# A change to a kernel

A Trainium2 kernel in raw Bass. Each change is traced through the code before it is run; then its result is given, and at the end why.

## The inputs

From the reference program:

~~~python
D_MODEL = 1024
BATCH = 1
SEQ = 256
DEPTH = 2
HEAD_DIM = 64
MIX_WIDTH = D_MODEL
N_HEADS_A = (MIX_WIDTH // 2) // (2 * HEAD_DIM)
DV_A = 2 * HEAD_DIM
N_HEADS_B = (MIX_WIDTH // 2) // HEAD_DIM
DILATED_PATTERNS = ((128, 1), (512, 4), (2048, 16))
N_HEADS_C = (MIX_WIDTH // 2) // HEAD_DIM
MOBA_BLOCK = 256
MOBA_TOPK = 3
MOBA_Q_CHUNK = 16
N_HEADS_D = (MIX_WIDTH // 2) // HEAD_DIM
FORGET_BIAS_INIT = 4.0
Q_BLOCK = 128
NUM_BUCKETS = 32
MAX_DISTANCE = 128
N_BIAS_HEADS = max(N_HEADS_A + N_HEADS_B, N_HEADS_C)
D_FF = -(-8 * D_MODEL // (3 * 256)) * 256
LN_EPS = 1e-5
DEEPNORM_ALPHA = (2 * DEPTH) ** 0.25
DEEPNORM_BETA = (8 * DEPTH) ** -0.25
ATTN_SCALE = HEAD_DIM ** -0.5
AB_SIZES = [N_HEADS_A * 2 * HEAD_DIM, N_HEADS_A * 2 * HEAD_DIM, N_HEADS_A * DV_A,
            N_HEADS_B * HEAD_DIM, N_HEADS_B * HEAD_DIM, N_HEADS_B * HEAD_DIM]
CD_SIZES = [N_HEADS_C * HEAD_DIM] * 3 + [N_HEADS_D * HEAD_DIM] * 3 + [N_HEADS_D]
IN_AB = sum(AB_SIZES)
def setup_inputs(seed=0):
    out = dict(first_inputs(seed))
    for name, value in second_inputs(seed + 1).items():
        if name != "x":
            out[name + "_2"] = value
    return out
def setup_inputs(seed=0):
    import zlib
    import numpy as np
    out = dict(_drawn_inputs(seed))
    spreads = {}
    factors = {'b_ada': 2.987,
     'diff_subln_g': 8.0,
     'forget_b': 24.696,
     'ssd_conv_b_2': 3.359,
     's5_a_re_2': 64.0,
     's5_b_re_2': 2.892,
     's5_b_im_2': 2.887,
     's5_c_re_2': 2.883,
     's5_c_im_2': 2.886,
     's5_b_glu_2': 8.0,
     'attn_q_norm_2': 8.0,
     'attn_k_norm_2': 8.0,
     'attn_rel_bias_2': 8.0,
     'pool_scale_2': 3.12}
    for name, (base, spread) in spreads.items():
        noise = np.random.default_rng([zlib.crc32(name.encode()), seed]).standard_normal(out[name].shape)
        drawn = base * np.exp(spread * noise) if base else spread * noise
        out[name] = jnp.asarray(drawn.astype(out[name].dtype))
    for name, factor in factors.items():
        out[name] = (out[name] * factor).astype(out[name].dtype)
    return out
~~~

## The kernel

This version passes the check below. Parts that the changes do not touch are left out, as marked.

~~~python
from contextlib import ExitStack
import numpy as np
import concourse.bass as bass
from concourse import mybir
F32 = mybir.dt.float32
F32R = mybir.dt.float32r
BF16 = mybir.dt.bfloat16
ACT = mybir.ActivationFunctionType
ALU = mybir.AluOpType
AX = mybir.AxisListType
P = 128
T = 256
TT = T // P
D = 1024
KC = D // P
FF = 2816
UC = 256
FC = FF // UC
# ... lines 19 to 30 left out
_PHASES = [("ab", 12), ("o_ab", 4), ("ff0", 33), ("cd", 12), ("o_cd", 4), ("ff1", 33), ("f1a", 33), ("even", 8),
# ... lines 32 to 38 left out
TR = {n: i for i, n in enumerate(["ab", "o_ab", "ff0", "cd", "o_cd", "ff1", "f1a", "even", "o_even", "f2a", "f1b",
                                  "odd", "o_odd", "f2b"])}
SUMS = {n: i for i, n in enumerate(["o_ab", "ff0", "o_cd", "ff1", "f1a", "o_even", "f2a", "f1b", "o_odd", "f2b"])}
FFN = {n: i for i, n in enumerate(["ff0", "ff1", "f1a", "f2a", "f1b", "f2b"])}
# ... lines 43 to 68 left out
def build_program(nc, a, out):
    ctx = ExitStack()
    with ctx:
# ... lines 72 to 127 left out
        gate1 = sb("gate1", [P, 2, D])
        pW = {"ab": (gate1[:, 1, 0:512], gate1[:, 1, 512:768]), "cd": (carve(late, 4096, 512), carve(late, 4608, 256)),
              "odd": (carve(late, 4096, 512), carve(late, 4608, 256))}
        ada_b = carve(late, 9216, 2, 512)
        first_b = gate1[:].rearrange("p a (b c) -> p (a b) c", c=512)
# ... lines 133 to 138 left out
        ada_out = [sem(f"ada_out{i}") for i in range(2)]
# ... lines 140 to 167 left out
        ffn_w = {
            "ff0": (a["w_ffn_in"][0], 0, a["w_ffn_in"][0], FF, a["w_ffn_out"][0]),
            "ff1": (a["w_ffn_in"][1], 0, a["w_ffn_in"][1], FF, a["w_ffn_out"][1]),
# ... lines 171 to 178 left out
        def blocks(z):
            return z.rearrange("p (b t) -> p b t", t=P)
        def backwards(z):
            return blocks(z)[:, :, ::-1]
        def toep_tile(row, heads):
            return bass.AP(toep, row * TOEP, [[1, P], [TOEP, heads], [1, T]])
        HEADS = {
            "ab": [(h, 64 * m, 128 * h, 128, h, 128 * h) for h in range(4) for m in range(2)]
            + [(4 + b // 2, 64 * (b % 2), 512 + 64 * b, 64, 4 + b, 512 + 64 * b) for b in range(8)],
            "cd": [(h // 2, 64 * (h % 2), 64 * h, 64, h, 64 * h) for h in range(8)]
            + [(4 + h // 2, 64 * (h % 2), 512 + 64 * h, 64, None, 512 + 64 * h) for h in range(8)],
            "odd": [(h // 2, 64 * (h % 2), 64 * h, 64, h, 64 * h) for h in range(8)],
        }
        PAIR0 = {"ab": 0, "cd": 8, "odd": 16}
        def copies(name, p):
            return {"ab": p if p <= 4 else 2 * p - 4, "cd": 12 + 2 * p, "odd": 28 + 2 * p}[name]
        def shared_values(name, p):
            return name == "ab" and p < 4
        LEAD, STEPS = 36, 13
        PARKED = {"ab": {4: 2}, "cd": {p: p for p in range(5)}, "odd": {0: 0}}
        TURN_BANK = {n: (0, 1, 2, 3) if n in ("ff0", "ff1") else (2, 3, 6, 7) if n == "f2a" else (4, 6, 5, 7) if n in FFN
                     else (4, 5, 6, 7) for n in TR}
        GU_BANK, ACT_BANK = (4, 5), 6
        SUM_BANK = {n: (4, 5, 6, 7) if n in ("o_ab", "o_cd") else (0, 1, 4, 5) if n == "o_even" else (0, 1, 2, 3) for n in SUMS}
        O_BANK = (4, 5, 0, 1)
        BUSY = {"ff0": (4, 5), "cd": (12, 5), "ff1": (4, 5), "f1a": (4, 5), "even": (0, 6)}
        BUSY_BANK = {n: 4 if n in ("ff0", "ff1") else 0 for n in TR}
# ... lines 206 to 215 stand in the diff
        ones_col = ones[:, 0:1]
        mx = carve(small, 0, 3, 2)
        sums = carve(small, 8, 4, 2)
        rs = carve(small, 16, 4, 2)
        stat = carve(small, 24, 2, 16)
        mv = carve(small, 56, 2, 2)
        std = carve(small, 60, 2)
        rstd = carve(small, 62, 2)
        lam = carve(small, 64, 8)
        hstat = carve(small, 72, 2, 16)
        hstd = carve(small, 104, 2, 16)
        eps_ln = small[:, 136:137]
        eps_rms = small[:, 137:138]
        neg_lam = small[:, 138:139]
        neg_mean = small[:, 450:451]
        ccol = carve(small, 140, 2, 16)
        a8 = small[0:8, 172:175]
        dsk = carve(small, 176, 8)
        lamrow = small[0:1, 192:448]
        xss = carve(small, 448, 2)
        junk = carve(mix, 3072, D)
        ROW = {"even": 0, "odd": 1}
        SET = 6144
        rows = mix[0:NCOL, SET:SET + P]
        rowC = mix[0:48, SET + 128:SET + 256]
        onehot = mix[0:NUM_BUCKETS, SET + 256:SET + 640]
        addc = mix[0:20, SET + 640:SET + 1024]
# ... lines 243 to 268 left out
        ML = gate1[:].rearrange("p a (n c) -> p (a n) c", c=P)
# ... lines 270 to 296 left out
        T32_ODD = {"ab": 0, "ff0": 2, "cd": 6, "ff1": 8, "f1a": 12, "even": 16}
        LN_TR = {0: "ff0", 1: "cd", 2: "ff1", 3: "f1a"}
# ... lines 299 to 977 left out
        def _(sp):
# ... lines 979 to 983 left out
            def qkv(name, w):
                n0 = START[name]
                with sp.Fori(0, 2) as m:
                    with sp.Fori(0, 2) as j:
# ... lines 988 to 995 left out
            def ffn(name):
# ... lines 997 to 1006 left out
                with sp.Fori(1, FC - 1) as i:
# ... lines 1008 to 1033 left out
            ffn("ff1")
# ... lines 1035 to 1048 left out
        def _(pool):
# ... lines 1050 to 1052 left out
            def ada(l, slot, c0, used):
                pool.wait_ge(ada_step[slot], used)
                pool.dma_start(ada_b[0:1, slot, :], a["b_ada"][l:l + 1, bass.ds(c0, 512)]).then_inc(ada_full[slot], 16)
                pool.dma_start(ada_raw[:, slot, :].rearrange("p (k c) -> p k c", k=KC),
                               a["w_ada"][l][:, bass.ds(c0, 512)].rearrange("(k p) c -> p k c", p=P))\
                    .then_inc(ada_full[slot], 16)
# ... lines 1059 to 1063 left out
            load(lamrow, a["diff_lambda"].rearrange("o a d -> o (a d)"))
            load(a8[:, 0:1], a["forget_b"].rearrange("o h -> h o"))
            load(a8[:, 1:2], a["ssd_dt_bias_2"].rearrange("o h -> h o"))
            load(a8[:, 2:3], a["ssd_a_log_2"].rearrange("o h -> h o"))
            load(dsk, a["ssd_d_2"].to_broadcast([P, 8]))
            load(poolc[:], a["k_pool"].to_broadcast([P, 64]))
            load(lower[:], a["k_lower"])
            load(upper[:], a["k_upper"])
            load(wsmall[:, 0], a["w_in_cd"][0][:, 3072:3080].rearrange("(k p) c -> p k c", p=P), ev("narrow_in"))
            load(wsmall[:, 1], a["even_w_in_2"][0][:, 1536:1544].rearrange("(k p) c -> p k c", p=P), ev("narrow_in"))
            pool.wait_ge(ev("toep_rows"), 2)
            pool.dma_start(toep.ap()[0:20, :], toepA).then_inc(toep_out, 16)
            pool.dma_start(toep.ap()[20:28, :], toepE).then_inc(toep_out, 16)
            pool.wait_ge(toep_out, 32)
            pool.wait_ge(ev("cols_tr"), 1)
            pool.dma_start(bias[:, 0:12, :], toep_tile(0, 12)).then_inc(toep_in, 16)
            pool.wait_ge(ada_step[1], 16)
            pool.wait_ge(unit_used, USED0 + 1)
            ada(0, 1, 3072, 16)
            pool.wait_ge(unit_used, USED0 + 2)
            ada(0, 0, 2048, 16)
            ada(0, 1, 3584, 24)
            ada(0, 0, 2560, 24)
            ada(0, 1, 4096, 32)
            ada(0, 1, 4608, 40)
            def load_ln(l, n):
                pool.dma_start(lnv[:, 0, :], a["ln_g"][l, n:n + 1, :].to_broadcast([P, D])).then_inc(ln_loaded, 16)
                pool.dma_start(lnv[:, 1, :], a["ln_b"][l, n:n + 1, :].to_broadcast([P, D])).then_inc(ln_loaded, 16)
# ... lines 1092 to 1097 stand in the diff
                    with pool.Fori(0, 2) as m:
                        with pool.Fori(0, 4) as j:
                            ada(1, 1, m * 3072 + j * 512, (m * 4 + j) * 8 + 48)
                    ada(0, 0, 5632, 40)
# ... lines 1102 to 1110 stand in the diff
            pool.memset(Cpad[:], 0.0).then_inc(ev("cpad_zero"), 1)
            pool.wait_ge(ev("cpad_zero"), 1)
            for ri, c in enumerate(("s5_c_re_2", "s5_c_im_2")):
                for g in range(8):
                    load(Cpad[16 * g:16 * g + 16, ri, :, 64 * (g % 2):64 * (g % 2) + 64],
                         a[c][0].rearrange("(m g) i p -> g i m p", g=8)[g], ev("s5_in"))
            def complex_mul(dst, u, w, tmp):
                step(pool.tensor_tensor(tmp[0], u[0], w[0], ALU.mult))
                step(pool.tensor_tensor(tmp[1], u[1], w[1], ALU.mult))
                step(pool.tensor_tensor(dst[0], tmp[0], tmp[1], ALU.subtract))
                step(pool.tensor_tensor(tmp[0], u[0], w[1], ALU.mult))
                step(pool.tensor_tensor(tmp[1], u[1], w[0], ALU.mult))
                step(pool.tensor_tensor(dst[1], tmp[0], tmp[1], ALU.add))
            pool.wait_ge(diag_ready, 2 * RMS["f1a"] + 2)
            for n in range(0, 16, 4):
                step(pool.memset(SD[:, 0, n:n + 4, :], 0.0))
                step(pool.memset(SD[:, 1, n:n + 4, :], 0.0))
                step(pool.memset(ML[:, n:n + 4, :], 0.0))
            for q in range(4):
                r = slice(32 * q, 32 * q + 32)
                step(pool.tensor_copy(idq[r, :], ident[r, r]))
            tmp16 = s5c[:, 14, :], s5c[:, 15, :]
            co, si, mag = s5c[:, 0, :], s5c[:, 1, :], s5c[:, 4, :]
            step(pool.tensor_tensor(power(1)[0], mag, co, ALU.mult))
            step(pool.tensor_tensor(power(1)[1], mag, si, ALU.mult))
            complex_mul(power(2), power(1), power(1), tmp16)
            complex_mul(power(3), power(2), power(1), tmp16)
# ... lines 1138 to 1206 left out
        def _(act_e):
# ... lines 1208 to 1217 left out
            def ada_evac(slot, cnt, gdst=None, cdst=None, b=None):
                act_e.wait_ge(ada_mm[slot], cnt + 2)
                if gdst is not None:
                    A(gdst, bank[b or 7][:], ACT.Copy, bias=1.0).then_inc(ada_out[slot], 1)
                else:
                    A(cdst, bank[b or (0, 3)[slot]][:, 0:4], ACT.Copy).then_inc(ada_out[slot], 1)
# ... lines 1224 to 1275 left out
            def mixer(name, o, l):
                n0, G0 = START[name], PAIR0[name]
                def evacuate(it, u):
# ... lines 1279 to 1283 left out
                    elif u == 1:
# ... lines 1285 to 1298 left out
                def ada_done(slot, cnt, b):
                    if slot == 0:
                        half, m = (cnt - 2) % 2, (cnt - 2) // 2 % 2
                        ada_evac(0, cnt, gdst=gate1[:, m, 512 * half:512 * half + 512], b=b)
                    else:
                        ada_evac(1, cnt, cdst=adaC[:, 0, 4 * cnt + 8:4 * cnt + 12], b=b)
# ... lines 1305 to 1308 left out
                for s in range(STEPS):
# ... lines 1310 to 1316 left out
                    elif p >= 1:
                        pair_out(name, p - 1, 3)
                    if s in ADA_DONE[l]:
                        ada_done(*ADA_DONE[l][s], 7)
                    if l == 1 and s == 0:
                        act_e.wait_ge(ev("x_done"), 4)
                    elif l == 1 and s == 2:
                        step(A(s5c[:, 6, :], colC[:, 32:48], ACT.Exp))
                        A(small[0:8, 175:176], a8[:, 2:3], ACT.Exp).then_inc(ev("s5_dt"), 1)
                        act_e.wait_ge(ev("fd_abs"), 1)
                        step(A(F8[0], F8[0], ACT.Exp))
                        A(F8[0], F8[0], ACT.Ln, bias=1.0).then_inc(ev("fd_ln"), 1)
                    elif l == 1 and s == 4:
                        act_e.wait_ge(ev("fd_cum"), 1)
                        A(head_pick, ident[0:8, 0:8], ACT.Copy, scale=-1.0)
                        A(F8H[:, 0:128], F8[3][:, 0:128], ACT.Copy)
                        A(F8H[:, 128:384], F8[3], ACT.Copy).then_inc(ev("forget_hi"), 1)
                    elif l == 1 and s == 6:
                        act_e.wait_ge(ev("s5_angle"), 1)
                        A(s5c[:, 4, :], s5c[:, 7, :], ACT.Exp).then_inc(ev("s5_sin"), 1)
                    if l == 0 and s == 10:
                        act_e.wait_ge(ev("sub_var"), 1)
                        A(hstd[:, 0, 0:8], hstat[:, 0, 0:8], ACT.Sqrt, bias=eps_ln, scale=1.0 / P).then_inc(ev("sub_std"), 1)
                    if s % 4 != 1 and s < 12:
                        u = 3 * (s // 4) + (2, None, 3, 4)[s % 4]
                        evacuate(u // 3, u % 3)
                        split_py(n0 + u + 3)
                act_e.wait_ge(unit_used, n0 + 11 + USED0 + 1)
                if l == 0:
                    upper_turned(1)
                else:
                    act_e.wait_ge(o_done, G0 + 4)
                    upper_parked(0, 2, True)
                evacuate(3, 2)
                if l == 1:
                    upper_parked(2, 2, True)
# ... lines 1353 to 1359 stand in the diff
                pair_probs(name, 7)
                pair_direct(name, 6, 6, 3).then_inc(oh_ready, 1)
# ... lines 1362 to 1368 stand in the diff
                def silu(i, tt):
                    if tt == 0:
                        act_e.wait_ge(gu_ready, i + (f + 1))
                    else:
                        act_e.wait_ge(unit_used, i * 3 + (n0 + USED0 + 1) if not isinstance(i, int) or i else n0 + USED0 + 2)
                    if name in RFFN and isinstance(i, int) and i == 0:
                        act_e.wait_ge(diag_ready, 2 * RMS[name] + tt + 1)
                    A(sil[:, tt, :], bank[GU_BANK[tt]][:, 0:UC], ACT.Silu, scale=rstd[:, tt:tt + 1] if name in RFFN else 1.0)\
                        .then_inc(sil_done, 1)
                def hidden(i, dst):
                    act_e.wait_ge(act_tr, i + (f + 1))
                    A(dst, bank[ACT_BANK][:].rearrange("p (a t) -> p a t", a=2), ACT.Copy).then_inc(act_hi, 1)
                silu(0, 0)
                split_py(n0 + 3)
                silu(0, 1)
                split_py(n0 + 4)
                hidden(0, aH[:])
                if name == "ff1":
                    A(s5c[:, 9, :], s5c[:, 8, :], ACT.Sin, scale=0.5).then_inc(ev("s5_sin"), 1)
                    A(s5c[:, 1, :], s5c[:, 8, :], ACT.Sin).then_inc(ev("s5_sin"), 1)
                def body(i, drive=None):
                    n = i * 3 + (n0 + 2)
                    split((n0 + 2) % RING, n, i + ((n0 + 2) // RING + 1))
                    if drive:
                        drive(0)
                    silu(i, 0)
                    if drive:
                        drive(1)
                    silu(i, 1)
                    split((n0 + 3) % RING, n + 1, i + ((n0 + 3) // RING + 1))
                    if drive:
                        drive(2)
                    hidden(i, aH[:])
                    split((n0 + 4) % RING, n + 2, i + ((n0 + 4) // RING + 1))
                if with_ada:
                    with act_e.Fori(0, 2) as m:
                        with act_e.Fori(0, 4) as j:
                            b = m * 4 + j
                            body(b + 1)
# ... lines 1408 to 1413 stand in the diff
                    output_weights()
                    body(FC - 2, drive_weights)
                    drive_weights(3)
                    drive_weights(4)
                else:
                    with act_e.Fori(1, FC - 1) as i:
                        body(i)
                split_py(n0 + 32)
                if name == "f1a":
                    drive_weights(5)
                silu(FC - 1, 0)
# ... lines 1425 to 1432 stand in the diff
                hidden(FC - 1, hH[:, 0:2, :])
                sqrt_table()
            def output_weights():
                for ri in range(2):
                    act_e.wait_ge(ev("s5_tr"), ri + 1)
                    A(CT0[:, ri], bank[7][:].rearrange("p (n c) -> p n c", n=16), ACT.Copy, scale=(1.0, -1.0)[ri])\
                        .then_inc(ev("s5_bc"), 1)
                act_e.wait_ge(ev("sd_ready"), 1)
                for ri in range(2):
                    last = A(SD3[:, ri], SD[:, ri, :, 96:P], ACT.Copy)
                last.then_inc(ev("sd3"), 1)
            def drive_weights(r):
                act_e.wait_ge(ev("sd3"), 1)
                act_e.wait_ge(ev("sd_tr"), r + 1)
                at = 4 * (r % 4)
                A(SD[:, r // 4, at:at + 4, :], bank[7][:].rearrange("p (n c) -> p n c", c=P), ACT.Copy)\
                    .then_inc(ev("sd_out"), 1)
            def sqrt_table():
                step(A(small[:, 139:140], eps_ln, ACT.Sqrt))
            def root(e, tt):
                act_e.wait_ge(var_ready, 2 * e + tt + 1)
                if tt == 0:
                    step(A(nat[:, 0, :], x[:, 0, :], ACT.Identity, accum_out=mv[:, 0, 0:1]))
                    step(A(neg_mean, mv[:, 0, 0:1], ACT.Copy, scale=-1.0 / D))
                    step(A(nat[:, 0, :], x[:, 0, :], ACT.Square, bias=neg_mean, accum_out=mv[:, 0, 1:2]))
                A(std[:, tt:tt + 1], mv[:, tt, 1:2], ACT.Sqrt, bias=eps_ln, scale=(1.0 / D, 1.0)[tt]).then_inc(std_ready, 1)
            def normed_piece(name, e, tt, half):
# ... lines 1460 to 1526 left out
            def first_ada(b):
                ada_evac(b % 2, b // 2, cdst=adaC[:, 0, 4 * b:4 * b + 4])
# ... lines 1529 to 1541 left out
            for l, (p, o, f) in enumerate((("ab", "o_ab", "ff0"), ("cd", "o_cd", "ff1"))):
# ... lines 1543 to 1548 left out
                ffn(f, with_ada=(l == 0))
# ... lines 1550 to 1572 left out
        def _(dve):
# ... lines 1574 to 1582 left out
            def ada(slot, cnt, first=None):
                if first is None:
                    dve.wait_ge(ada_full[slot], cnt * 32 - 32)
                dve.wait_ge(ada_mm[slot], cnt + 1)
                acc = ada_acc[:, slot, :]
                rows_b = ada_b[:, slot, :] if first is None else first_b[:, first, :]
                for k in range(KC):
                    if first is not None and k % (KC // 2) == 0:
                        dve.wait_ge(ev(f"ada_in{first}{2 * k // KC}"), 16)
                    src = ada_raw[:, slot, 512 * k:512 * k + 512] if first is None else first_raw[first][2 * k // KC][:, k % (KC // 2), :]
                    if k:
                        dve.wait_ge(ada_step[slot], cnt * 8 + k)
                    STT(acc, src, silc[:, k:k + 1], rows_b if k == 0 else acc, ALU.mult, ALU.add)\
                        .then_inc(ada_step[slot], 1)
# ... lines 1597 to 1610 left out
            def transposed(name, scale=None, offset=None, whole=True, groups=4, direct=False):
# ... lines 1612 to 1625 left out
                for g in range(groups):
# ... lines 1627 to 1630 left out
                    for c in (2 * g, 2 * g + 1):
# ... lines 1632 to 1635 left out
                        elif sc is not None:
# ... lines 1637 to 1676 left out
            def mixer(name, o, l):
# ... lines 1678 to 1688 left out
                def forget(s):
# ... lines 1690 to 1697 left out
                    elif s == 3:
# ... lines 1699 to 1702 left out
                    elif s == 4:
                        s5_angle()
                    elif s == 5:
# ... lines 1706 to 1710 left out
                for s in range(STEPS):
# ... lines 1712 to 1725 left out
                    elif l == 0 and s == 11:
# ... lines 1727 to 1737 left out
                    if s % 4 and s < 12:
                        split_py(n0 + 3 * (s // 4) + (None, 5, 6, 7)[s % 4])
                pair_normalise(name, 6)
                if l == 0:
                    lower_turned(1)
                else:
                    for g in range(2):
                        lower_parked(4 * TR[o] + g, 2 * g, 2, 2 * g).then_inc(tl_ready, 1)
                lower_parked(4 * TR[o] + 2, 4, 1, PARKED[name][4])
                lower_direct(5, 3).then_inc(tl_ready, 1)
                dve.wait_ge(tl_ready, 4 * TR[o] + 3)
                dve.sem_inc(o_done, 1)
                split_py(n0 + 14)
                ada_pieces(14)
                pair_maxima(name, 7, (0, 1))
                split_py(n0 + 15)
                pair_normalise(name, 7)
                dve.wait_ge(oh_ready, l + 1)
                lower_direct(6, 3).then_inc(o_done, 1)
                ada_pieces(15)
                dve.wait_ge(th_ready, 4 * TR[o] + 4)
                lower_direct(7, 3).then_inc(tl_ready, 1)
                ada_pieces(16)
                split_py(n0 + 16)
                if l == 0:
                    dve.wait_ge(ada_out[1], 7)
                    join(0, 0, 16)
# ... lines 1765 to 1771 stand in the diff
                    dve.wait_ge(sil_done, i * 2 + (2 * f + tt + 1))
                    up = bank[GU_BANK[tt]][:, UC:2 * UC]
                    if name in RFFN:
                        STT(act[:, tt, :], up, rstd[:, tt:tt + 1], sil[:, tt, :], ALU.mult, ALU.mult).then_inc(act_mul, 1)
                    else:
                        TTn(act[:, tt, :], up, sil[:, tt, :], ALU.mult).then_inc(act_mul, 1)
                def hidden(i, high, low):
                    dve.wait_ge(act_hi, i + (f + 1))
                    TTn(low, bank[ACT_BANK][:].rearrange("p (a t) -> p a t", a=2), high.bitcast(F32), ALU.subtract).then_inc(act_lo, 1)
                product(0, 0)
                split_py(n0 + 3)
                product(0, 1)
                split_py(n0 + 4)
                hidden(0, aH[:], aL[:])
                def body(i):
                    n = i * 3 + (n0 + 2)
                    split((n0 + 2) % RING, n)
                    product(i, 0)
                    product(i, 1)
                    split((n0 + 3) % RING, n + 1)
                    hidden(i, aH[:], aL[:])
                    split((n0 + 4) % RING, n + 2)
                if with_ada:
                    with dve.Fori(0, 2) as m:
                        with dve.Fori(0, 4) as j:
                            b = m * 4 + j
                            ada(1, b + 6)
                            body(b + 1)
# ... lines 1800 to 1805 stand in the diff
                if name == "ff1":
                    s5_factors()
                split_py(n0 + 32)
                product(FC - 1, 0)
                product(FC - 1, 1)
                hidden(FC - 1, hH[:, 0:2, :], hL[:, 0:2, :])
                split_py(n0 + 33)
            def y_in(tt, h, name):
                if (tt, h) != (1, 1):
                    dve.wait_ge(y_part, 3 * SUMS[name] + 2 * tt + h + 1)
                else:
                    dve.wait_ge(unit_used, START[name] + (33 if name in FFN else 4) + USED0)
            def layer_norm(e, gate, y, first=None):
                def gated(tt, h):
                    y_in(tt, h, y)
                    at = slice(512 * h, 512 * h + 512)
                    return TTn(nat[:, tt, at], bank[SUM_BANK[y][2 * tt + h]][:], gate1[:, gate, at], ALU.mult)
                def normalise(tt):
                    dve.wait_ge(std_ready, 2 * e + tt + 1)
                    step(dve.reciprocal(rstd[:, tt:tt + 1], std[:, tt:tt + 1]))
                    if tt == 0:
                        TS(x[:, 0, :], x[:, 0, :], neg_mean, rstd[:, 0:1], ALU.add, ALU.mult).then_inc(nat_ready, 1)
                    else:
                        TS(x[:, 1, :], x[:, 1, :], mv[:, 1, 0:1], rstd[:, 1:2], ALU.subtract, ALU.mult).then_inc(nat_ready, 1)
                gated(0, 0)
                step(gated(0, 1))
                STT(x[:, 0, :], x[:, 0, :], ALPHA, nat[:, 0, :], ALU.mult, ALU.add).then_inc(var_ready, 1)
                for h in range(2):
# ... lines 1834 to 1853 left out
            def residual(y, last=False):
                for tt in range(TT):
                    for h in range(2):
# ... lines 1857 to 1859 left out
                        elif h == 1:
                            ins.then_inc(nat_ready, 1)
                        elif tt == 1:
# ... lines 1863 to 1906 left out
            for s, k in ((lo_ready, LO0), (unit_used, USED0), (proj_evac, EVAC0), (nat_ready, 2), (ada_mm[0], 1),
                         (ada_mm[1], 1), (ada_out[0], 1), (ada_out[1], 1)):
# ... lines 1909 to 1918 left out
            ada(0, 0, 0)
            dve.wait_ge(ev("first_b"), 16)
            ada(1, 0, 1)
# ... lines 1922 to 1925 left out
            ada(0, 1, 2)
# ... lines 1927 to 1935 left out
            ada(1, 1, 3)
# ... lines 1937 to 1946 left out
            dve.wait_ge(ada_out[0], 3)
            dve.wait_ge(ada_out[1], 3)
# ... lines 1949 to 2002 left out
                    split_py(START[name] + 2)
                    affine(e, 0)
                    affine(e, 1)
                    return
                layer_norm(e, gate, y, name)
                split_py(START[name] + 1)
                lower_piece(name, 0, 1)
                if name == "f1a":
                    affine(e, 0)
                lower_piece(name, 1, 0)
                lower_piece(name, 1, 1)
                if name != "f1a":
                    split_py(START[name] + 2)
                    affine(e, 0)
                affine(e, 1)
                if name == "f1a":
                    row_scale(name, 0)
                    row_scale(name, 1)
                    split_py(START[name] + 2)
            e = 0
            for l, (p, o, f) in enumerate((("ab", "o_ab", "ff0"), ("cd", "o_cd", "ff1"))):
                mixer(p, o, l)
                normed(e, 0, o)
                ffn(f, with_ada=(l == 0))
                if l == 0:
                    dve.wait_ge(ada_out[0], 7)
                    dve.wait_ge(ada_out[1], 15)
# ... lines 2030 to 2035 stand in the diff
                gain = lambda at, l=l: (lambda c: cols[:, at + 8 * l + c:at + 8 * l + c + 1])
                if l == 1:
                    rms_pieces("f2a", f1, C_FF1 + 8)
                ffn(f1)
                residual(f1)
                rms_turned(p, gain(C_MIX), l == 1)
                if l == 0:
                    even_dve(dve, step, split_py, lower_part)
                else:
                    odd_dve(dve, step, split_py, pair_maxima, pair_normalise, lower_parked, lower_direct)
                rms_pieces(o, f2, C_FF2 + 8 * l)
                ffn(f2)
            residual("f2b", last=True)
        @block.tensor
        def _(pe):
            mm = pe.matmul
            def unit_in(slot, n):
                pe.wait_ge(lo_ready, n + (LO0 + 1))
                return (wH[:, slot, :].rearrange("p (k c) -> p k c", k=KC), wL[:, slot, :].rearrange("p (k c) -> p k c", k=KC))
            def by_halves():
                return [(half, k) for half in range(2) for k in range(KC)]
            def by_pairs():
                return [(half, k) for pair in range(KC // 2) for half in range(2) for k in (2 * pair, 2 * pair + 1)]
            def opens(name, half, k, i):
                return k == 0 and i == 0 and (not name or half == 0)
            def cols_unit(slot, n, dst, name=None):
                H, L = unit_in(slot, n)
# ... lines 2063 to 2123 left out
            def ada(l, slot, cnt, gate, b=None):
                pe.wait_ge(ada_step[slot], cnt * 8 + 8)
                pe.wait_ge(ada_out[slot], cnt + 1)
                acc = ada_acc[:, slot, :]
                if gate:
                    mm(bank[b or 7][:], ones[:], acc, start=True, stop=True).then_inc(ada_mm[slot], 1)
                else:
                    b = bank[b or (0 if slot == 0 else 3)]
                    for u in range(4):
                        last = mm(b[:, u:u + 1], acc[:, u * P:u * P + P], ones_col, start=True, stop=True)
                    last.then_inc(ada_mm[slot], 1)
# ... lines 2135 to 2217 left out
            def mixer(name, o, l):
# ... lines 2219 to 2256 left out
                        last.then_inc(unit_used, 1)
                def ada_turn(slot, cnt, b):
                    ada(l, slot, cnt, slot == 0, b)
                dense(0, 16)
                if l == 1:
                    pe.wait_ge(t32_ready, T32["cd"] + 2)
                    pe.wait_ge(t32_odd, T32_ODD["cd"] + 2)
                    narrow(0).then_inc(ev("fd_mm"), 1)
                dense(16, LEAD)
                for s in range(STEPS):
                    p = s // 2
                    if s % 2 == 0:
                        if p >= 1:
                            turn(p - 1)
                        scores(p)
                    elif p >= 1:
                        values(p - 1)
                    if l == 0 and s == 12:
                        evacuated(10)
                        turn_o(0)
                        turn_o(1)
                    dense(LEAD + 12 * s, LEAD + 12 * s + 12)
                    if l == 1 and s == 5:
                        pe.wait_ge(ev("fd_abs"), 1)
                    if l == 0 and s in (6, 8, 11):
                        pe.wait_ge(ada_out[0 if s == 8 else 1], 5 if s == 11 else 4)
                    if s in ADA_TURN[l]:
# ... lines 2284 to 2295 stand in the diff
                values(6)
                out_half(1, 1)
                out_half(2, 0)
                turn(7)
                out_half(2, 1, (0,))
# ... lines 2301 to 2307 stand in the diff
                def half_unit(slot, half, tt):
                    H, L = (w[:, slot, :].rearrange("p (k c) -> p k c", k=4) for w in (wH, wL))
                    for k in range(4):
                        c, t = 4 * half + k, slice(tt * P, tt * P + P)
                        for i, (h, w) in enumerate(((hH[:, c, t], H), (hH[:, c, t], L), (hL[:, c, t], H))):
                            last = mm(bank[GU_BANK[tt]][:], h, w[:, k, :], start=(half == 0 and k == 0 and i == 0),
                                      stop=(half == 1 and k == 3 and i == 2), skip_group_check=True)
                    if tt == 1:
                        last.then_inc(unit_used, 1)
                    elif half == 1:
                        last.then_inc(gu_ready, 1)
                def turn_act(i):
                    pe.wait_ge(act_mul, i * 2 + (2 * f + 2))
                    for tt in range(TT):
                        for ft in range(2):
                            last = pe.transpose(bank[ACT_BANK][:, ft * T + tt * P:ft * T + tt * P + P], act[:, tt, ft * P:ft * P + P], ident[:])
                    last.then_inc(act_tr, 1)
                def lower_half(slot, n, i, weights=None):
                    pe.wait_ge(lo_ready, n + (LO0 + 1))
                    pe.wait_ge(act_mul, i * 2 + (2 * f - 1))
                    half_unit(slot, 0, 0)
                    if weights:
                        weights(0)
                    pe.wait_ge(act_mul, i * 2 + 2 * f)
                    half_unit(slot, 0, 1)
                    if weights:
                        weights(1)
                def upper_half(slot, n, weights=None):
# ... lines 2336 to 2342 left out
                def body(i, first=False, weights=(None, None, None)):
                    n = i * 3 + (n0 - 1)
                    lower_half((n0 + 2) % RING, n, i, weights[0])
                    if first:
                        turn_act(0)
                    upper_half((n0 + 3) % RING, n + 1, weights[1])
                    pe.wait_ge(act_lo, i + f)
                    rows_unit((n0 + 4) % RING, n + 2, aH, aL, 0, first)
                    if weights[2]:
                        weights[2](0)
                    turn_act(i)
                if name not in XPART:
                    keep_busy(TURN_BANK[name][0], BUSY[name][0])
                    turn_tile(name, 0)
                    keep_busy(BUSY_BANK[name], BUSY[name][1])
                pe.wait_ge(lo_ready, n0 + (LO0 + 1))
                pe.wait_ge(tl_ready, ready + 1)
                half_unit(n0 % RING, 0, 0)
                turn_tile(name, 1)
                pe.wait_ge(lo_ready, n0 + (LO0 + 2))
                pe.wait_ge(tl_ready, ready + 2)
                half_unit((n0 + 1) % RING, 1, 0)
                pe.wait_ge(tl_ready, ready + 3)
                half_unit(n0 % RING, 0, 1)
                pe.wait_ge(tl_ready, ready + 4)
                half_unit((n0 + 1) % RING, 1, 1)
                body(1, first=True)
                if with_ada:
                    ada_late(0)
                    with pe.Fori(1, 8) as b:
                        body(b + 1)
                        ada_late(b)
# ... lines 2375 to 2380 stand in the diff
                    body(FC - 2, weights=(output_weights, drive_weights, lambda h: drive_weights(2)))
                else:
                    with pe.Fori(2, FC - 1) as i:
                        body(i)
# ... lines 2385 to 2392 stand in the diff
                rows_half(a_slot, aH, aL, 0, 0, False, False, None, (0,))
                if last:
                    drive_weights(7)
                turn_act(FC - 1)
                rows_half(a_slot, aH, aL, 0, 0, False, False, None, (1,))
                rows_half(a_slot, aH, aL, 0, 1, False, False, None, (0,))
                pe.wait_ge(lo_ready, n0 + 32 + (LO0 + 1))
                pe.wait_ge(act_lo, FC + f)
                rows_half(b_slot, hH, hL, 0, 0, False, True)
                rows_half(a_slot, aH, aL, 0, 1, False, False, None, (1,)).then_inc(unit_used, 1)
                if after:
                    if last:
                        pe.wait_ge(ev("sd_out"), 8)
                    turn_tile(after, 0)
                rows_half(b_slot, hH, hL, 0, 1, False, True, None, (0,))
                rows_half(b_slot, hH, hL, 0, 1, False, True, None, (1,)).then_inc(unit_used, 1)
            def output_weights(i):
                if i:
                    pe.wait_ge(ev("s5_bc"), 1)
                else:
                    pe.wait_ge(ev("s5_in"), 16 * 18)
                for m in range(4):
                    last = pe.transpose(bank[7][:, m * P:m * P + P], Cpad[:, i, m, :], ident[:])
                last.then_inc(ev("s5_tr"), 1)
            def drive_weights(r):
                if r:
                    pe.wait_ge(ev("sd_out"), r)
# ... lines 2420 to 2426 left out
            def ada_late(b):
                pe.wait_ge(ada_step[1], b * 8 + 56)
                pe.wait_ge(ada_out[1], b + 7)
# ... lines 2430 to 2435 left out
            ada(0, 0, 0, False)
            ada(0, 1, 0, False)
# ... lines 2438 to 2446 left out
            ada(0, 0, 1, False)
            ada(0, 1, 1, False)
            pe.wait_ge(ev("lam_row"), 1)
            mm(bank[1][:, 384:385], ones[0:1, :], lam[0:1, 5:6], start=True, stop=True).then_inc(ev("lam_col"), 1)
            pe.wait_ge(ada_out[0], 3)
            for l, (p, o, f) in enumerate((("ab", "o_ab", "ff0"), ("cd", "o_cd", "ff1"))):
# ... lines 2453 to 2455 left out
                ffn(f, with_ada=(l == 0))
# ... lines 2457 to 2479 left out
~~~

## The check

Each version is built for the chip and then run in the instruction-level simulator with its race detector on. The run must end, and the outputs must be finite and agree with the reference within bounds. A version can fail by a data race, a semaphore race, a deadlock, NaN or inf, wrong values, a read of memory that it has not written, or a refusal by the build. The simulator fills memory that was never written with NaN and refuses most reads of bytes that still belong to an earlier tile.

## Change 1, to the kernel above

~~~diff
--- before.py
+++ after.py
@@ -206,10 +206,10 @@
         ADA_STEPS = ({1: [(1, 2, 0, 4)], 2: [(1, 2, 4, 8)], 3: [(0, 2, 0, 3)], 4: [(0, 2, 3, 6)], 5: [(0, 2, 6, 8), (1, 3, 0, 1)],
                       6: [(1, 3, 1, 5)], 7: [(1, 3, 5, 8)], 8: [(0, 3, 0, 3)], 9: [(0, 3, 3, 6)], 10: [(0, 3, 6, 8)],
                       11: [(1, 4, 0, 4)], 12: [(1, 4, 4, 8)], 14: [(1, 5, 0, 3)], 15: [(1, 5, 3, 6)], 16: [(1, 5, 6, 8)]},
-                     {s + 4 * i: [(0, 6 + i, *((0, 3), (3, 6), (6, 8))[s - 2])] for s in (2, 3, 4) for i in range(4)})
-        ADA_TURN = ({3: (1, 2), 6: (0, 2), 8: (1, 3), 11: (0, 3), 13: (1, 4)}, {5: (0, 6), 9: (0, 7), 13: (0, 8)})
-        ADA_DONE = ({4: (1, 2), 7: (0, 2), 9: (1, 3), 12: (0, 3), 13: (1, 4)}, {6: (0, 6), 10: (0, 7), 13: (0, 8)})
-        ADA_LAST = ((1, 5), (0, 9))
+                     {s + 4 * i: [(0, 6 + i, *((0, 3), (3, 6), (6, 8))[s - 2])] for s in (2, 3, 4) for i in range(2)})
+        ADA_TURN = ({3: (1, 2), 6: (0, 2), 8: (1, 3), 11: (0, 3), 13: (1, 4)}, {5: (0, 6), 9: (0, 7)})
+        ADA_DONE = ({4: (1, 2), 7: (0, 2), 9: (1, 3), 12: (0, 3), 13: (1, 4)}, {6: (0, 6), 10: (0, 7)})
+        ADA_LAST = (1, 5)
         BEFORE_RMS = ("f1a", "f2a", "f1b", "f2b")
         RMS = {n: i for i, n in enumerate(["f1a", "even", "f2a", "f1b", "odd", "f2b"])}
         RFFN = {n: i for i, n in enumerate(["f1a", "f2a", "f1b", "f2b"])}
@@ -1092,6 +1092,8 @@
             for l in range(2):
                 pool.wait_ge(nat_ready, 2 * TR[("o_ab", "o_cd")[l]] + 2)
                 load_ln(l, 0)
+                if l == 1:
+                    ada(1, 0, 5632, 72)
                 if l == 0:
                     pool.dma_start(bias[:, 0:8, :], toep_tile(12, 8)).then_inc(toep_in, 16)
                     ada(0, 0, 5120, 32)
@@ -1102,9 +1104,9 @@
                 pool.wait_ge(ln_used, 2 * l + 1)
                 load_ln(l, 1)
                 if l == 0:
-                    with pool.Fori(0, 2) as m:
-                        with pool.Fori(0, 2) as j:
-                            ada(1, 0, m * 3072 + j * 512 + 2048, (m * 2 + j) * 8 + 48)
+                    ada(1, 0, 2048, 48)
+                    ada(1, 0, 2560, 56)
+                    ada(1, 0, 5120, 64)
             pool.wait_ge(ln_used, 4)
             load(bbin[:, 0], a["s5_b_re_2"][0].rearrange("(n g) p i -> (g p) n i", g=2), ev("s5_in"))
             load(bbin[:, 1], a["s5_b_im_2"][0].rearrange("(n g) p i -> (g p) n i", g=2), ev("s5_in"))
@@ -1353,7 +1355,8 @@
                 act_e.wait_ge(o_done, G0 + 5)
                 upper_parked(4, 1, False)
                 pair_direct(name, 5, 5, 3).then_inc(th_ready, 1)
-                ada_done(*ADA_DONE[l][13], 2)
+                if l == 0:
+                    ada_done(*ADA_DONE[l][13], 2)
                 split_py(n0 + 14)
                 pair_copy(name, 6, 2, 3)
                 split_py(n0 + 15)
@@ -1362,7 +1365,8 @@
                 split_py(n0 + 16)
                 pair_copy(name, 7, 2, 3)
                 pair_direct(name, 7, 7, 3).then_inc(th_ready, 1)
-                ada_done(*ADA_LAST[l], 2)
+                if l == 0:
+                    ada_done(*ADA_LAST, 2)
                 sqrt_table()
             def ffn(name, with_ada=False):
                 n0, f = START[name], 11 * FFN[name]
@@ -1408,6 +1412,11 @@
                             ada_evac(1, b + 6, cdst=adaC[:, 1, bass.ds(b * 4, 4)], b=7)
                     body(9)
                     ada_evac(0, 4, gdst=gate1[:, 1, 0:512], b=7)
+                elif name == "ff1":
+                    with act_e.Fori(1, FC - 2) as i:
+                        body(i)
+                    body(9)
+                    ada_evac(0, 8, gdst=gate1[:, 1, 0:512], b=7)
                 elif name == "f1a":
                     with act_e.Fori(1, FC - 2) as i:
                         body(i)
@@ -1425,8 +1434,8 @@
                 if name == "f1a":
                     drive_weights(6)
                 silu(FC - 1, 1)
-                if with_ada:
-                    ada_evac(0, 5, gdst=gate1[:, 1, 512:1024], b=7)
+                if with_ada or name == "ff1":
+                    ada_evac(0, 5 if with_ada else 9, gdst=gate1[:, 1, 512:1024], b=7)
                 if name == "f1a":
                     drive_weights(7)
                 split_py(n0 + 33)
@@ -1765,7 +1774,7 @@
                 dve.wait_ge(tl_ready, 4 * TR[o] + 4)
                 dve.sem_inc(o_done, 1)
                 dve.sem_inc(nat_ready, 2)
-                dve.wait_ge(ada_out[0], (5, 11)[l])
+                dve.wait_ge(ada_out[0], (5, 9)[l])
             def ffn(name, with_ada=False):
                 n0, f = START[name], 11 * FFN[name]
                 def product(i, tt):
@@ -1800,6 +1809,12 @@
                     ada(0, 4)
                     body(9)
                     ada(0, 5)
+                elif name == "ff1":
+                    ada(0, 8)
+                    with dve.Fori(1, FC - 2) as i:
+                        body(i)
+                    ada(0, 9)
+                    body(9)
                 else:
                     with dve.Fori(1, FC - 1) as i:
                         body(i)
@@ -2030,6 +2045,8 @@
                     join(1, 1, 0)
                     join(2, 1, 16)
                     join_rms(3, C_FF1)
+                else:
+                    dve.wait_ge(ada_out[0], 11)
                 normed(e + 1, 1, f)
                 e += 2
             for l, (f1, p, o, f2) in enumerate((("f1a", "even", "o_even", "f2a"), ("f1b", "odd", "o_odd", "f2b"))):
@@ -2284,12 +2301,15 @@
                         ada_turn(*ADA_TURN[l][s], 7)
                 values(5)
                 out_half(0, 0, (0,))
-                ada_turn(*ADA_TURN[l][13], 2)
+                if l == 0:
+                    ada_turn(*ADA_TURN[l][13], 2)
                 out_half(0, 0, (1,))
-                pe.wait_ge(ada_out[0], (5, 9)[l])
+                if l == 0:
+                    pe.wait_ge(ada_out[0], 5)
                 evacuated(11)
                 out_half(0, 1)
-                pe.wait_ge(ada_out[1 - l], (6, 10)[l])
+                if l == 0:
+                    pe.wait_ge(ada_out[1], 6)
                 turn(6)
                 scores(7)
                 out_half(1, 0)
@@ -2301,7 +2321,8 @@
                 values(7)
                 out_half(2, 1, (1,))
                 out_half(3, 0)
-                ada_turn(*ADA_LAST[l], 2)
+                if l == 0:
+                    ada_turn(*ADA_LAST, 2)
                 out_half(3, 1)
             def ffn(name, after=None, with_ada=False):
                 n0, f, ready = START[name], 11 * FFN[name], 4 * TR[name]
@@ -2375,6 +2396,11 @@
                     body(9)
                     pe.wait_ge(ada_out[1], 15)
                     ada(0, 0, 4, True, 7)
+                elif name == "ff1":
+                    with pe.Fori(2, FC - 2) as i:
+                        body(i)
+                    body(9)
+                    ada(1, 0, 8, True, 7)
                 elif name == "f1a":
                     with pe.Fori(2, FC - 2) as i:
                         body(i)
@@ -2385,8 +2411,8 @@
                 last = name == "f1a"
                 lower_half((n0 + 29) % RING, n0 + 29, FC - 1, (lambda h: drive_weights(3 + h)) if last else None)
                 upper_half((n0 + 30) % RING, n0 + 30, (lambda h: drive_weights(5 + h)) if last else None)
-                if with_ada:
-                    ada(0, 0, 5, True, 7)
+                if with_ada or name == "ff1":
+                    ada(1 - with_ada, 0, 5 if with_ada else 9, True, 7)
                 a_slot, b_slot = (n0 + 31) % RING, (n0 + 32) % RING
                 pe.wait_ge(lo_ready, n0 + 31 + (LO0 + 1))
                 pe.wait_ge(act_lo, FC - 1 + f)
~~~

### Trace

1. The diff in order.
   - Tables: `ADA_STEPS[1]` loses counts 8 and 9. `ADA_TURN[1]` and `ADA_DONE[1]` lose key 13. `ADA_LAST` becomes one pair.
   - Pool: layer-1 slot-0 loads are unrolled (columns 2048, 2560, 5120), and 5632 moves after the `o_cd` wait with `used` 72.
   - ScalarE mixer: both bank-2 `ada_done` calls are kept only for l == 0.
   - ScalarE ffn: for `ff1`, evacuations of counts 8 and 9 from bank 7 into `gate1[:, 1, :]`.
   - VectorE mixer end: wait on `ada_out[0]` goes from 11 to 9.
   - VectorE ffn: `ada(0, 8)`, loop 1..8, `ada(0, 9)`, `body(9)`.
   - VectorE top level: wait `ada_out[0]` 11 before `normed(e + 1, 1, f)`.
   - TensorE mixer: bank-2 turns and two `ada_out` waits only for l == 0.
   - TensorE ffn: for `ff1`, loop 2..8, `body(9)`, count 8 into bank 7; after the last `upper_half`, count 9 into bank 7.

2. Tables. Does an `ADA_STEPS[1]` key now go missing? Keys are 2, 3, 4, 6, 7, 8. VectorE still calls `ada_pieces(14)`, `(15)` and `(16)` with no entry for l = 1. The body of `ada_pieces` is left out, so how it looks keys up is not visible. Key 5 was already absent from the old l = 1 table. The `ADA_TURN` and `ADA_DONE` uses at 13 are guarded by `if l == 0`.

3. Pool loads. The old formula `m * 3072 + j * 512 + 2048` gave 2048, 2560, 5120, 5632 with `used` 48, 56, 64, 72. The new calls give the same pairs. Count c needs `ada_step[0]` at 8c, which is all eight steps of count c-1; count 9 needs 72, which `ada(0, 8)` supplies. Can the pool queue block something that `ada(0, 8)` needs? `load_ln(1, 0)` stands before the 72 wait, so the `o_cd` norm gets its rows; `load_ln(1, 1)` comes after it, and is first wanted after `ff1`. The count-8 load, at 64, depends on count 7, finished in the `cd` mixer. No cycle there.

4. `cd` mixer. `ada_out[0]` starts at 1 and rises by one per count, so after counts 0..7 it is 9. The VectorE wait of 9 is therefore right: counts 6 and 7 give m = (cnt-2)//2%2 = 0, gate 0, which the `o_cd` norm reads.
   Removed TensorE waits: `ada_out[0]` 9 and 10, plus those inside `ada_turn` (`ada_step[0]` 72, `ada_out[0]` 9). The 10 released bank 2 after count 8, which no longer goes there. It also implied ScalarE had passed `pair_direct(name, 5, 5, 3)`. Does `turn(6)` or `values(6)` need that? ScalarE issues `pair_copy(name, 6, 2, 3)` after that call on a strict FIFO queue, but the waits inside `turn` and `values` are left out. This stays open.

5. `ff1` banks and gates. `GU_BANK` is 4, 5, `ACT_BANK` is 6, and `TURN_BANK` and `SUM_BANK` are 0..3, so bank 7 is not among the printed uses of `ff1`. Count 9 on TensorE waits `ada_out[0]` >= 10, which is ScalarE's evacuation of count 8, so bank 7 is drained before its second matmul. The destination `gate1[:, 1, :]` is the half the old code wrote for counts 8 and 9, and the new wait of 11 orders both evacuations before the norm. Whether `ada_raw`, `ada_b` and `ada_acc` share bytes with something live in `ff1` depends on left-out lines.

6. `ada(0, 8)` on VectorE. It waits `ada_full[0]` >= 8*32-32 = 224. Seven loads (counts 2..8) of 32 give 224. It waits `ada_mm[0]` >= 9: the start value 1 plus counts 0..7 gives 9. Both are met by the time `ff1` begins, so it runs and takes `ada_step[0]` to 72.

7. The loops of `ff1`. FC = 2816 / 256 = 11, f = 11 * 1 = 11. VectorE has done `product(0, ·)`, then `Fori(1, 9)` does i = 1..8. Each product adds one to `act_mul`; `ff0` left 22, so after i = 8 the value is 22 + 18 = 40.
   TensorE `body(1, first=True)`, then `Fori(2, 9)`: i = 2..8. `body(8)` ends in `turn_act(8)`, waiting `act_mul` >= 16 + 24 = 40, which is met.

8. `ada(0, 9)` on VectorE, placed before `body(9)`. `dve.wait_ge(ada_full[slot], cnt * 32 - 32)` needs 256: the eighth load, issued after `ada_step[0]` 72, supplies it. Then `dve.wait_ge(ada_mm[slot], cnt + 1)` needs `ada_mm[0]` >= 10. At that point it holds 9, so the tenth unit must come from count 8's matmul, `ada(1, 0, 8, True, 7)`. Where is that on TensorE? After `body(9)`.

9. Can TensorE finish `body(9)` without VectorE's `body(9)`?
   - `lower_half` waits `act_mul` >= 18 + 21 = 39 and then 40: met.
   - `upper_half` has its body left out, and its unit also needs the weight splits, some of them in VectorE's `body(9)`.
   - `pe.wait_ge(act_lo, i + f)` needs 20, which `hidden(8)` reaches: 11 from `ff0` plus i = 0..8 gives 20.
   - The last statement, `turn_act(i)`, waits `act_mul` >= 9*2 + (2*11 + 2) = 42.

   Only `product(9, 0)` and `product(9, 1)` raise it from 40 to 42, and both stand in VectorE's `body(9)`, behind `ada(0, 9)`.

10. The cycle. VectorE at `ada(0, 9)` waits for `ada_mm[0]` 10. TensorE gives that only after `turn_act(9)`, which waits for `act_mul` 42. VectorE gives that only after `ada(0, 9)`. Could a pull-ahead on TensorE break it? The Trainium skill's TensorE page allows only weight loads to move ahead; matmuls start and complete in program order, so count 8's matmul cannot pass the transposes of `turn_act(9)`.
    Is the start value of `ada_mm` perhaps 2? The printed list has `(ada_mm[0], 1)`, and ScalarE's `ada_mm` wait of `cnt + 2` for a finished matmul agrees with 1.

11. Contrast with `ff0`. There VectorE runs `ada(0, 4)`, `body(9)`, `ada(0, 5)`, so `product(9)` precedes the wait on count 4's matmul, and TensorE reaches `ada(0, 0, 4, True, 7)`. The `ff1` branch has the last two in the other order. ScalarE cannot help: its `ada_evac(0, 8, ...)` needs the same `ada_mm[0]` 10.

12. Weighing. The open points (bytes under `ada_raw` in `ff1`, waits inside `turn`, key lookup in `ada_pieces`) rest on unseen lines. The wait cycle rests on printed lines and holds on every schedule, at i = 9 of `ff1`. The forecast is a hang: VectorE and TensorE should stop waiting on each other.

Verdict before the run: it deadlocks (chance of passing: 3 in 100).

### Result

The version deadlocked.

~~~text
DeadlockException: Deadlock detected!
simulate(): machine quiescent with 26 timeline(s) still parked — deadlock:
  core 0 I-1975: parked on SemWait { wait: SyncWait { sync_type: semaphore, id: 130, ant_name: Some("act_tr"), wait_mode: sem_ge_imm, wait_value: Some(21), wait_reg: None }, receive_overhead_ns: 8 }
  core 0 I-351: parked on SemWait { wait: SyncWait { sync_type: semaphore, id: 106, ant_name: Some("lo_ready"), wait_mode: sem_ge_imm, wait_value: Some(98), wait_reg: None }, receive_overhead_ns: 0 }
  core 0 I-3785: parked on SemWait { wait: SyncWait { sync_type: semaphore, id: 111, ant_name: Some("ada_mm0"), wait_mode: sem_ge_imm, wait_value: Some(10), wait_reg: None }, receive_overhead_ns: 7 }
[cut]
~~~

## Trying a fix

Steps 8 to 10 already found this fault: `ada_mm0` 10 is VectorE's wait in `ada(0, 9)`, and `act_tr` 21 is 9 + 11 + 1, ScalarE's `hidden(9)`. The `lo_ready` 98 line names no engine, and the list is cut. Running `body(9)` first, as `ff0` does, breaks the cycle.

~~~diff
--- before.py
+++ after.py
@@ -1814,6 +1814,6 @@
                     with dve.Fori(1, FC - 2) as i:
                         body(i)
+                    body(9)
                     ada(0, 9)
-                    body(9)
                 else:
                     with dve.Fori(1, FC - 1) as i:
~~~

`body(9)` raises `act_mul` to 42, so TensorE finishes `turn_act(9)` and issues count 8, which takes `ada_mm[0]` to 10. `ada(0, 9)` then takes `ada_step[0]` to 80 before TensorE's count 9, and `ada_out[0]` ends at 1 + 10 = 11. The new order adds no count. What remains is a fault that the hang hid: bytes of `ada_raw`, `ada_b` or `ada_acc` reused in `ff1` by left-out lines. The order proven in `ff0` outweighs that. Chance of passing: 77 in 100.

The patched version passed the check.

The run confirms that with `body(9)` first the counts 8 and 9 get through `ff1`, and that none of the faults feared in left-out lines shows in the check. The patch cures the wait cycle and keeps the whole move of both counts out of `cd`. It gives up only the placing of count 9's steps ahead of `body(9)`. The patched version was not run on a chip.

## Why change 1 failed

The rule comes from the code: in-order queues whose waits form a cycle never drain. Before the change counts 8 and 9 ran in the `cd` mixer, so no wait on their matmuls stood in `ff1`. A chip should hang too, since the Trainium skill's TensorE page keeps matmuls in program order and VectorE's queue strictly first in, first out; not run there.

The trace in hindsight. Steps 8 to 10 decided it and hold. Step 9 has one false clause: "its unit also needs the weight splits, some of them in VectorE's `body(9)`". TensorE's `body(9)` starts at n0 + 26 and uses units n0 + 26 to n0 + 28, which VectorE splits in `body(8)`; VectorE's `body(9)` splits n0 + 29 to n0 + 31. ScalarE reaching `hidden(9)` also means that `gu_ready` for 9 had arrived. The cycle is unaffected. Step 4's list of removed TensorE waits is also incomplete: the removed `ADA_LAST` turn of count 9 carried `ada_step[0]` 80 and `ada_out[0]` 10.

Steps 2, 4 and 5 left `ada_pieces`, the waits in `turn` and the bytes of `ada_raw` to left-out lines. The patched version keeps all three as the change left them and passes, so the check finds no fault there; that says nothing of a chip.

To carry over. When a producer and consumer handshake is moved into or beside a pipelined loop, mark where each engine's step stands among its loop bodies. Then check that no engine waits for another's step that stands behind a wait for something the first engine produces only after its own wait.
